# A change to a kernel

A Trainium2 kernel in raw Bass. Each change is traced through the code before it is run; then its result is given, and at the end why.

## The inputs

From the reference program:

~~~python
D_MODEL = 2048
BATCH = 1
SEQ = 512
DEPTH = 1
N_META = 16
RMS_EPS = 1e-6
HEAD_DIM = 128
ATT_Q_HEADS = 8
ATT_KV_HEADS = 2
ATT_GROUP = ATT_Q_HEADS // ATT_KV_HEADS
WINDOW = 128
ATT_BLOCK = 128
ROPE_THETA = 500000.0
ROPE_DIM = HEAD_DIM // 4
HGRN_HEADS = 8
HGRN_DK = 128
HGRN_DV = 128
HGRN_CHUNK = 64
ATT_WIDTH = ATT_Q_HEADS * HEAD_DIM
HGRN_WIDTH = HGRN_HEADS * HGRN_DV
MIX_WIDTH = ATT_WIDTH + HGRN_WIDTH
Q_COLS = ATT_Q_HEADS * HEAD_DIM
KV_COLS = ATT_KV_HEADS * HEAD_DIM
HK = HGRN_HEADS * HGRN_DK
HV = HGRN_HEADS * HGRN_DV
IN_SPLITS = [Q_COLS, KV_COLS, KV_COLS, HK, HK, HV, HV]
IN_COLS = sum(IN_SPLITS)
PEER_HEADS = 8
PEER_NKEYS = 128
PEER_N = PEER_NKEYS * PEER_NKEYS
PEER_DKEY = 256
PEER_DHALF = PEER_DKEY // 2
PEER_TOPK = 16
PEER_TOKEN_BLOCK = 128
kernel_name = "hymba_swa_sink_hgrn2_peer_block"
_drawn_inputs = setup_inputs
def setup_inputs(seed: int = 0) -> dict:
    key = jax.random.key(seed)
    ks = jax.random.split(key, 16)
    f32 = jnp.float32
    def nrm(k, shape, scale):
        return jax.random.normal(k, shape, f32) * scale
    return {
        "x": nrm(ks[0], (BATCH, SEQ, D_MODEL), 1.0),
        "meta_tokens": nrm(ks[1], (N_META, D_MODEL), 1.0),
        "hgrn_lb_logits": nrm(ks[2], (DEPTH + 1, HK), 0.5),
        "ln_mix_g": 1.0 + nrm(ks[3], (DEPTH, D_MODEL), 0.02),
        "w_in": nrm(ks[4], (DEPTH, D_MODEL, IN_COLS), D_MODEL ** -0.5),
        "q_norm_g": 1.0 + nrm(ks[5], (DEPTH, HEAD_DIM), 0.02),
        "k_norm_g": 1.0 + nrm(ks[6], (DEPTH, HEAD_DIM), 0.02),
        "attn_sinks": nrm(ks[7], (DEPTH, ATT_Q_HEADS), 0.5),
        "hgrn_norm_g": 1.0 + nrm(ks[8], (DEPTH, HV), 0.02),
        "w_out": nrm(ks[9], (DEPTH, MIX_WIDTH, D_MODEL), MIX_WIDTH ** -0.5),
        "ln_ffn_g": 1.0 + nrm(ks[10], (DEPTH, D_MODEL), 0.02),
        "peer_w_q": nrm(ks[11], (DEPTH, D_MODEL, PEER_HEADS * PEER_DKEY), D_MODEL ** -0.5),
        "peer_sub_keys": nrm(ks[12], (DEPTH, PEER_HEADS, 2, PEER_NKEYS, PEER_DHALF), PEER_DHALF ** -0.5),
        "peer_u": nrm(ks[13], (DEPTH, PEER_N, D_MODEL), D_MODEL ** -0.5),
        "peer_v": nrm(ks[14], (DEPTH, PEER_N, D_MODEL), 0.25),
    }
def setup_inputs(seed=0):
    import zlib
    import numpy as np
    out = dict(_drawn_inputs(seed))
    spreads = {}
    factors = {'ln_mix_g': 3.263,
     'q_norm_g': 8.0,
     'k_norm_g': 8.0,
     'attn_sinks': 8.0,
     'hgrn_norm_g': 13.053,
     'ln_ffn_g': 26.136}
    for name, (base, spread) in spreads.items():
        noise = np.random.default_rng([zlib.crc32(name.encode()), seed]).standard_normal(out[name].shape)
        drawn = base * np.exp(spread * noise) if base else spread * noise
        out[name] = __import__('jax').numpy.asarray(drawn.astype(out[name].dtype))
    for name, factor in factors.items():
        out[name] = (out[name] * factor).astype(out[name].dtype)
    return out
~~~

## The kernel

This version passes the check below. Parts that the changes do not touch are left out, as marked.

~~~python
import itertools
from contextlib import ExitStack
import numpy as np
import concourse.bass as bass
from concourse import mybir
ALU = mybir.AluOpType
ACT = mybir.ActivationFunctionType
AX = mybir.AxisListType
F32 = mybir.dt.float32
F32R = mybir.dt.float32r
U32 = mybir.dt.uint32
U8 = mybir.dt.uint8
P = 128
D = 2048
DC = D // P
T = 512
TB = T // P
M = 16
L = M + T
HD = 128
QH, KVH = 8, 2
GROUP = QH // KVH
RH = 8
ROPE = 32
HALF = ROPE // 2
EPS = 1e-6
# ... lines 27 to 31 left out
PH, NK, TOPK = 8, 128, 16
PC = 512
KB = 1024
DENSE_TB = 3
TD = DENSE_TB * P
BASE = 16512
class Count:
    def __init__(self, eng, sem):
        self.eng, self.sem, self.n, self.reg, self.per = eng, sem, 0, None, 0
    def up(self, ins):
        ins.then_inc(self.sem, 1)
        self.n += 1
    def link(self, ins):
        self.up(ins)
        self.wait()
    def wait(self):
        self.eng.wait_ge(self.sem, self.n if self.reg is None else self.reg * self.per + self.n)
    def enter(self, reg, per):
        self.reg, self.per, self.start = reg, per, self.n
    def leave(self, trips):
        assert self.n - self.start == self.per, (self.n - self.start, self.per)
        self.n = self.start + trips * self.per
        self.reg = None
class Place:
    def __init__(self, nc):
        self.nc = nc
# ... lines 58 to 61 left out
def inverse_root(dve, link, out, square, root, spare):
    link(dve.reciprocal(out, root))
    link(dve.tensor_tensor(spare, out, out, ALU.mult))
    link(dve.tensor_tensor(spare, spare, square, ALU.mult))
    link(dve.tensor_scalar(spare, spare, -0.5, 1.5, ALU.mult, ALU.add))
    link(dve.tensor_tensor(out, out, spare, ALU.mult))
def norm_rows(nc, tag, tiles, scaled_tiles, meta, gain, parts, columns, ident, place, kb, stream,
              loads, consts=None, sums=None, pool_first=None, pool_last=None):
    n = len(tiles) + (meta is not None)
    hi, lo = parts
    used = []
    with ExitStack() as ctx:
        def sem(name):
            used.append(ctx.enter_context(nc.semaphore(f"{tag}_{name}")))
            return used[-1]
        loaded = [sem(f"loaded{i}") for i in range(n)] if sums is None else []
        summed, summed_too, meaned, rooted = sem("summed"), sem("summed_too"), sem("meaned"), sem("rooted")
        scaled, turned, high, low = sem("scaled"), sem("turned"), sem("high"), sem("low")
        meta_turned, meta_whole_ready, meta_high = (sem("meta_turned"), sem("meta_whole_ready"),
                                                    sem("meta_high"))
        chain = sem("chain")
        stat = place(f"{tag}_stat", [P, 4, 8], F32, kb)
# ... lines 84 to 86 left out
        banks = [ctx.enter_context(nc.psum_tensor(f"{tag}_bank{b}", [P, TB, P], F32)) for b in range(NORM_BANKS)]
# ... lines 88 to 96 left out
        def _(act):
            act.wait_ge(chain, 1)
            if sums is None:
                count = 0
                for i, (rows, m, at) in enumerate(sources()):
# ... lines 102 to 104 left out
                    if count:
                        act.wait_ge(summed, count)
                    act.activation(squares[0][0:m, :], rows, ACT.Square,
                                   accum_out=stat[0:m, 0, at:at + 1]).then_inc(summed, 1)
                    count += 1
            act.wait_ge(meaned, 1)
            act.activation(stat[:, 2, 0:n], stat[:, 1, 0:n], ACT.Sqrt).then_inc(rooted, 1)
            stream.split_first_high(act)
            for c in range(DC):
                act.wait_ge(turned, c + 1)
                act.activation(columns(hi, c), banks[c % NORM_BANKS][:, :, :], ACT.Copy,
                               scale=gain[:, c:c + 1]).then_inc(high, 1)
            if meta is not None:
                act.wait_ge(meta_whole_ready, 1)
                act.copy(hi[:, :, 0:M], meta_whole[:, :, :]).then_inc(meta_high, 1)
# ... lines 120 to 127 left out
        def _(dve):
# ... lines 129 to 132 left out
            if sums is None:
                for i, (rows, m, at) in enumerate(sources()):
                    if at == by_dve:
                        dve.wait_ge(loaded[i], 16)
                        dve.scalar_tensor_tensor(squares[1][:, :], rows, 1.0, rows, ALU.mult, ALU.mult,
                                                 accum_out=stat[:, 0, at:at + 1]).then_inc(summed_too, 1)
                dve.wait_ge(summed, n - 1)
# ... lines 140 to 142 left out
            dve.tensor_scalar(stat[:, 1, 0:n], stat[:, 0, 0:n], 1.0 / D, EPS,
                              ALU.mult, ALU.add).then_inc(meaned, 1)
            dve.wait_ge(rooted, 1)
# ... lines 146 to 149 left out
            if meta is not None:
                dve.tensor_scalar(meta, meta, stat[0:M, 3, TB:TB + 1], None, ALU.mult).then_inc(scaled, 1)
            for c in range(DC):
                dve.wait_ge(high, c + 1)
                dve.scalar_tensor_tensor(columns(lo, c), banks[c % NORM_BANKS][:, :, :], gain[:, c:c + 1],
                                         columns(hi, c).bitcast(F32), ALU.mult, ALU.subtract)\
                    .then_inc(low, 1)
# ... lines 157 to 165 left out
        def _(pe):
            if consts:
                pe.wait_ge(*consts)
            def turn(tb, c):
                return pe.transpose(banks[c % NORM_BANKS][:, tb, :], scaled_tiles[tb][:, c * P:(c + 1) * P],
                                    ident[:, :])
            for tb in range(TB):
                pe.wait_ge(scaled, tb + 1)
                for c in range(NORM_BANKS):
                    last = turn(tb, c)
                    if tb == TB - 1:
                        last.then_inc(turned, 1)
            if meta is not None:
                pe.wait_ge(scaled, n)
                for c in range(DC):
                    last = pe.transpose(meta_bank[:, c, :], meta[:, c * P:(c + 1) * P], ident[0:M, 0:M])
                last.then_inc(meta_turned, 1)
            for c in range(NORM_BANKS, DC):
                pe.wait_ge(low, c - NORM_BANKS + 1)
                for tb in range(TB):
                    last = turn(tb, c)
                last.then_inc(turned, 1)
    return used
NORM_BANKS = 6
SPAN = 2
STEPS = DC // SPAN
# ... lines 192 to 203 stand in the diff
    def load(self, sp, p, g, ahead=False):
        if not ahead:
            sp.wait_ge(self.low, p * self.steps + (g - RAW + 1))
        sp.dma_start(self.raw[:, g % RAW], self.src[p, :, g * self.span:(g + 1) * self.span, :])\
            .then_inc(self.loaded[g % RAW], 16)
    def load_start(self, sp):
        for g in range(RAW):
            self.load(sp, 0, g, ahead=True)
    def load_rest(self, sp, pieces):
        for g in range(RAW, self.steps):
            self.load(sp, 0, g)
        with sp.Fori(1, pieces) as p:
            for g in range(self.steps):
                self.load(sp, p, g)
    def split_high(self, act, p, g):
        act.wait_ge(self.loaded[g % RAW], p * (16 * self.steps // RAW) + 16 * (g // RAW + 1))
        act.wait_ge(self.used, p * self.steps + (g + 1))
        act.copy(self.hi[:, g % 2], self.raw[:, g % RAW]).then_inc(self.high, 1)
    def split_first_high(self, act):
        for g in range(2):
            act.wait_ge(self.loaded[g], 16)
            act.copy(self.hi[:, g], self.raw[:, g]).then_inc(self.high, 1)
# ... lines 226 to 228 left out
    def split_low(self, eng, p, g):
        eng.wait_ge(self.high, p * self.steps + (g + 1))
        eng.tensor_tensor(self.lo[:, g % 2], self.raw[:, g % RAW], self.hi[:, g % 2].bitcast(F32),
                          ALU.subtract).then_inc(self.low, 1)
    def split_low_rest(self, eng, pieces):
        for g in range(2, self.steps):
            self.split_low(eng, 0, g)
        with eng.Fori(1, pieces) as p:
# ... lines 237 to 240 left out
    def await_step(self, pe, p, g):
        pe.wait_ge(self.low, p * self.steps + (g + 1))
    def release(self, ins):
        ins.then_inc(self.used, 1)
    def await_piece(self, eng, p):
        eng.wait_ge(self.used, p * self.steps + (self.steps + 2))
    def parts(self, g, c):
        return self.hi[:, g % 2, c], self.lo[:, g % 2, c]
def product(pe, out, left, right, first, last):
    pe.matmul(out, left[0], right[0], start=first, stop=False)
    pe.matmul(out, left[1], right[0], start=False, stop=False)
    return pe.matmul(out, left[0], right[1], start=False, stop=last)
META_PIECES, PLAIN_PIECES, TURNED_PIECES = 3, 4, 4
NAT_PIECES = META_PIECES + PLAIN_PIECES
# ... lines 255 to 258 left out
KV_PIECE, HI_PIECE, Q_PIECE, HG_PIECE = 0, 1, 3, 5
def project(nc, place, kb, stream, hn, nat, nat_meta, meta_row, turned, cst, spent):
# ... lines 261 to 263 left out
    with ExitStack() as ctx:
        def sem(name):
            used.append(ctx.enter_context(nc.semaphore(f"proj_{name}")))
            return used[-1]
        unit_done = sem("unit_done")
        even_free, odd_free, meta_free = sem("even_free"), sem("odd_free"), sem("meta_free")
        meta_turned, meta_kept, waited = sem("meta_turned"), sem("meta_kept"), sem("waited")
        banks = [ctx.enter_context(nc.psum_tensor(f"proj_bank{b}", [P, PC], F32)) for b in range(4)]
        meta_bank = ctx.enter_context(nc.psum_tensor("proj_meta", [P, PC], F32))
        turn_bank = ctx.enter_context(nc.psum_tensor("proj_turn", [P, 4, M], F32))
        squared, meaned, rooted = sem("squared"), sem("meaned"), sem("rooted")
        opened, chain, gated = sem("opened"), sem("chain"), sem("gated")
# ... lines 276 to 279 left out
        stat = place("proj_stat", [P, KVH, 4, TB * qk + 1], F32, kb + 12.75)
# ... lines 281 to 283 left out
        def gates(k):
# ... lines 285 to 298 left out
        def _(pe):
# ... lines 300 to 315 left out
            def natural(p, with_meta):
                for g in range(STEPS):
                    stream.await_step(pe, p, g)
                    for s in range(SPAN):
                        c = g * SPAN + s
                        w = stream.parts(g, s)
                        for tb in range(TB):
# ... lines 323 to 326 left out
                            if c == DC - 1 and tb < TB - 1:
                                last.then_inc(unit_done, 1)
# ... lines 329 to 335 left out
            def turned_piece(p, with_meta, turn_last):
                for g in range(STEPS):
                    stream.await_step(pe, p, g)
                    for s in range(SPAN):
                        c = g * SPAN + s
                        w = stream.parts(g, s)
                        for cb in range(4):
# ... lines 343 to 347 left out
                            if c == DC - 1 and cb < 3:
                                last.then_inc(unit_done, 1)
# ... lines 350 to 360 left out
        def _(dve):
            dve.sem_inc(even_free, 2)
            link = Count(dve, chain).link
            def empty_natural(p):
                for tb in (0, 2):
                    dve.wait_ge(unit_done, p * 3 + (tb + 1))
                    dve.tensor_copy(nat[:, p, tb, :], banks[tb][:, :]).then_inc(even_free, 1)
            def empty_turned(p):
                for cb in (0, 2):
                    dve.wait_ge(unit_done, p * 3 + (cb + 1))
                    dve.tensor_copy(turned[:, p * 4 + (cb - 4 * NAT_PIECES), M:L], banks[cb][:, :])\
                        .then_inc(even_free, 1)
            def queries_and_keys(g):
# ... lines 374 to 378 left out
                dve.wait_ge(squared, g + 1)
# ... lines 380 to 383 left out
                dve.tensor_scalar(stat[:, g, 1, :], stat[:, g, 0, :], 1.0 / HD, EPS,
                                  ALU.mult, ALU.add).then_inc(meaned, 1)
                dve.wait_ge(rooted, g + 1)
# ... lines 387 to 412 left out
            for k in range(4):
# ... lines 414 to 416 left out
                dve.tensor_tensor(gates(k), gates(k), gain.to_broadcast([P, 2, PC]), ALU.mult)\
                    .then_inc(gated, 1)
            for p in range(NAT_PIECES, GATE_PIECE):
                empty_turned(p)
            for k in range(4):
                dve.wait_ge(opened, k + 5)
                pair = query[:, 2 * k:2 * k + 2, :]
                dve.tensor_tensor(pair, pair, sigmoids[:, k], ALU.mult).then_inc(gated, 1)
# ... lines 425 to 428 left out
        def _(act):
# ... lines 430 to 492 left out
            def openings(which, step):
                k = step - 1
                if k == 0:
                    emptied(p_of_openings[which] - 1)
                    if which:
                        act.wait_ge(gated, 4)
# ... lines 499 to 516 left out
            act.wait_ge(gated, 8)
# ... lines 518 to 526 left out
def attend(nc, place, kb, nat, nat_meta, mix, cst, load_keep, spent):
    pairs = GROUP * TB // 2
    qk = GROUP + 1
    with ExitStack() as ctx:
        def sem(name):
            return ctx.enter_context(nc.semaphore(f"att_{name}"))
# ... lines 533 to 541 left out
        chain = sem("chain")
        turned, turned_out, key_out = sem("turned"), sem("turned_out"), sem("key_out")
        scores_done, scores_free, soft_ready = sem("scores_done"), sem("scores_free"), sem("soft_ready")
        exp_done, probs_turned, probs_out = sem("exp_done"), sem("probs_turned"), sem("probs_out")
        out_done, out_free = sem("out_done"), sem("out_free")
# ... lines 547 to 562 left out
        def _(act):
            for g in range(KVH):
                for k in range(qk):
                    act.wait_ge(turned, g * qk + k + 1)
                    if k == 0:
                        act.wait_ge(out_done, g * pairs + 1)
# ... lines 569 to 572 left out
                for s in range(pairs + 1):
# ... lines 574 to 584 left out
                    if s:
                        r = s - 1
                        act.wait_ge(probs_turned, g * pairs + r + 1)
                        if r >= 2:
                            act.wait_ge(out_done, g * pairs + r)
# ... lines 590 to 592 left out
        def _(dve):
# ... lines 594 to 596 left out
            for g in range(KVH):
                dve.wait_ge(turned, g * qk + qk)
                dve.wait_ge(out_done, g * pairs + 1)
                link(dve.tensor_copy(sinks[:, :], cst["sinks"][:, pl(g * GROUP, GROUP)]))
                dve.tensor_copy(kT[:, 0:M], t_bank[:, 0, 0:M]).then_inc(key_out, 1)
                for s in range(pairs + 2):
# ... lines 603 to 622 left out
                    if s >= 2:
                        r = s - 2
                        h, a = where(r)
                        dve.wait_ge(out_done, g * pairs + r + 2)
# ... lines 627 to 631 left out
        def _(pe):
            ident = cst["ident"]
            pe.sem_inc(out_done, 1)
            for g in range(KVH):
                for k in range(qk):
# ... lines 637 to 644 left out
                    last.then_inc(turned, 1)
                pe.wait_ge(turned_out, (g + 1) * qk)
                pe.wait_ge(key_out, g + 1)
                for s in range(pairs + 2):
# ... lines 649 to 679 left out
                    if s >= 2:
# ... lines 681 to 685 left out
                        value = pl(g * HD + KVH * HD, HD)
                        for u in range(2):
                            n = 2 * a + u
                            pe.matmul(o_bank[b][:, u, :], probsT[:, b, u, P:BAND],
                                      nat[:, KV_PIECE, n, value], start=True, stop=False)
                            if n:
                                pe.matmul(o_bank[b][:, u, :], probsT[:, b, u, 0:P],
                                          nat[:, KV_PIECE, n - 1, value], start=False, stop=False)
                            last = pe.matmul(o_bank[b][:, u, :], probsT_meta[:, b, u, :],
                                             nat_meta[:, KV_PIECE, value], start=False, stop=True)
                        last.then_inc(out_done, 1)
def rotate(dve, link, x1, x2, a, b, cos, sin):
    dve.tensor_tensor(a, x1, sin, ALU.mult)
    link(dve.tensor_tensor(b, x2, sin, ALU.mult))
    dve.tensor_tensor(x1, x1, cos, ALU.mult)
    link(dve.tensor_tensor(x2, x2, cos, ALU.mult))
    dve.tensor_tensor(x1, x1, b, ALU.subtract)
    link(dve.tensor_tensor(x2, x2, a, ALU.add))
# ... lines 704 to 710 stand in the diff
            return ctx.enter_context(nc.semaphore(f"rec_{name}"))
        def bank(name, shape):
            return ctx.enter_context(nc.psum_tensor(f"rec_{name}", shape, F32))
        keys = place("rec_keys", [P, RH, L], F32, kb)
        logs = place("rec_logs", [P, RH, L], F32, kb + 16.5)
# ... lines 716 to 718 left out
        scores = [place(f"rec_scores{b}", [P, TB, P], F32, at) for b, at in enumerate((kb + 45, spare_kb))]
        q_in = [place(f"rec_q_in{b}", [P, T], F32, at) for b, at in enumerate((kb + 47, spare_kb + 2))]
        k_out = place("rec_k_out", [P, L], F32, kb + 49)
        gap_out = place("rec_gap_out", [P, L], F32, kb + 51.5)
        k_now = place("rec_k_now", [P, T], F32, kb + 54)
        grown = place("rec_grown", [P, T], F32, kb + 56)
        k_outT = place("rec_k_outT", [P, TB, HD], F32, kb + 58)
# ... lines 726 to 732 stand in the diff
        opened, logged, bounds, summed = sem("opened"), sem("logged"), sem("bounds"), sem("summed")
        gap_ready, decay_ready, half_ready = sem("gap_ready"), sem("decay_ready"), sem("half_ready")
        gram_done, gram_out, copied = sem("gram_done"), sem("gram_out"), sem("k_now_copied")
# ... lines 736 to 743 stand in the diff
        o_bank = bank("o", [P, TB, HD])
        block = ctx.enter_context(nc.Block())
        def value(h, c):
            return nat[:, value_piece(h), c, pl(value_column(h), HD)]
        def value_piece(h):
            return h // 4 + HI_PIECE
        def value_column(h):
            return (h % 4) * HD
        def by_pairs(eng, head):
            for h in range(2):
                head(h, h)
            with eng.Fori(1, RH // 2 - 1) as i:
                for b in range(2):
                    head(i * 2 + b, b)
            for h in range(RH - 2, RH):
                head(h, h % 2)
        def turn(b, l):
            return (LEVELS * b + l) % 2
        def split(ap, l):
# ... lines 763 to 769 stand in the diff
            pool.wait_ge(keys_ready, 1)
            pool.wait_ge(summed, 1)
            def head(h, hb):
                b_real = logs[:, h, M:L]
                def gap(l):
                    m = P >> (l + 1)
                    b, d = split(b_real, l), split(gaps[:, turn(hb, l), :], l)
# ... lines 777 to 790 left out
            by_pairs(pool, head)
        @block.scalar
        def _(act):
            act.sem_inc(decay_ready, 2)
            act.sem_inc(edge_ready, 1)
            act.sem_inc(out_copied, 1)
# ... lines 797 to 808 left out
            act.wait_ge(summed, 1)
            def copy_out(h):
                act.wait_ge(out_done, h + (OUT_AHEAD + 1))
                for tb in range(TB):
                    act.activation(squares[:, :], o_bank[:, tb, :], ACT.Square,
                                   accum_out=stat[:, 0, tb, pl(h, 1)]).then_inc(squared, 1)
                    act.wait_ge(squared, h * TB + (tb + 1))
                act.copy(mix[:, :, pl(h * HD + QH * HD, HD)], o_bank[:, :, :])\
                    .then_inc(out_copied, 1)
            def head(h, hb):
# ... lines 819 to 828 left out
                for l in range(LEVELS):
                    b = turn(hb, l)
# ... lines 831 to 836 left out
                        act.copy(k_outT[:, 0:TB - 1, :], k_bank[:, 0:TB - 1, :])
                        act.copy(k_outT[0:M, TB - 1, :], k_bank[0:M, TB - 1, :])\
                            .then_inc(k_turned_out, 1)
                    if l == 4 and later:
# ... lines 841 to 848 stand in the diff
            pe.sem_inc(gram_done, GRAM_AHEAD)
            pe.sem_inc(out_done, OUT_AHEAD)
            def outputs(h, hb):
                pe.wait_ge(gram_out, h * grams + (grams + 1))
                pe.wait_ge(in_out_ready, h * 2 + 2)
                pe.wait_ge(state_ready, h * TB + TB)
                pe.wait_ge(out_copied, h + 1)
# ... lines 856 to 859 left out
                last.then_inc(out_done, 1)
            def head(h, hb):
# ... lines 862 to 902 left out
        def _(dve):
# ... lines 904 to 924 left out
            last.then_inc(summed, 1)
            dve.wait_ge(summed, 1)
# ... lines 927 to 934 left out
            def head(h, hb):
# ... lines 936 to 958 left out
                dve.wait_ge(out_done, h + 1)
# ... lines 960 to 964 left out
                for l in range(2, LEVELS):
                    half(l)
                    pick(l - 2)
                    if l == 4:
                        dve.wait_ge(update_done, h + 1)
                        dve.wait_ge(out_done, h + (OUT_AHEAD))
                        dve.tensor_copy(state[:, 0, :], u_bank[:, TB - 1, :])\
                            .then_inc(state_ready, 1)
                        for c in range(TB - 1):
                            dve.wait_ge(state_ready, h * TB + (c + 1))
                            dve.scalar_tensor_tensor(state[:, c + 1, :], state[:, c, :],
                                                     grown[:, (c + 1) * P - 1:(c + 1) * P],
                                                     u_bank[:, c, :], ALU.mult, ALU.add)\
                                .then_inc(state_ready, 1)
                if not isinstance(h, int) or h < RH - 1:
                    gap_to_end(h + 1)
                pick(LEVELS - 2)
# ... lines 982 to 1003 stand in the diff
            return ctx.enter_context(nc.semaphore(f"out_{name}"))
# ... lines 1005 to 1010 stand in the diff
        block = ctx.enter_context(nc.Block())
        @block.sync
        def _(sp):
            sp.wait_ge(turned, DC)
            sp.dma_start(h[:, :, :], x.rearrange("(b p) d -> p b d", p=P)).then_inc(x_loaded, 16)
            stream.load_rest(sp, OUT_PIECES)
            next_loads(sp)
        @block.gpsimd
        def _(pool):
            stream.split_first_low(pool)
            stream.split_low_rest(pool, OUT_PIECES)
# ... lines 1022 to 1056 stand in the diff
                act.activation(squares[:, :], h[:, tb, pl(p * PC, PC)], ACT.Square,
                               accum_out=sums[:, tb, pl(p, 1)]).then_inc(squared, 1)
# ... lines 1059 to 1064 stand in the diff
                    if 1 <= g <= TB:
                        square(p - 1, g - 1)
            for tb in range(TB):
                square(OUT_PIECES - 1, tb)
# ... lines 1069 to 1078 stand in the diff
                    if tb < TB - 1:
                        dve.wait_ge(unit_done, p * (TB - 1) + (tb + 1))
                    else:
                        stream.await_piece(dve, p)
                    cols = h[:, tb, pl(p * PC, PC)]
                    dve.tensor_tensor(cols, cols, banks[tb][:, :], ALU.add).then_inc(added, 1)
# ... lines 1085 to 1088 left out
def route(nc, place, kb, stream, xT, picks, cst, plain_stored):
    with ExitStack() as ctx:
        def sem(name):
            return ctx.enter_context(nc.semaphore(f"route_{name}"))
# ... lines 1093 to 1107 left out
        chain, scores_used, shifted, exp_done = (sem("chain"), sem("scores_used"), sem("shifted"),
# ... lines 1109 to 1125 left out
        def _(pool):
# ... lines 1127 to 1133 left out
            def head(m, s, first):
# ... lines 1135 to 1143 left out
        def _(pe):
# ... lines 1145 to 1155 left out
            def head(m, s, first):
                for g in range(QSTEPS):
                    stream.await_step(pe, m, g)
# ... lines 1159 to 1174 left out
        def _(act):
# ... lines 1176 to 1181 left out
            def head(m, s, first, last=False):
# ... lines 1183 to 1207 left out
        def _(dve):
# ... lines 1209 to 1212 left out
            def top16(rows, rests, values, places):
                take_wait()
                for part in range(2):
                    cols = slice(8 * part, 8 * part + 8)
                    src = rows if part == 0 else rests
# ... lines 1218 to 1235 left out
            def head(m, s, first):
# ... lines 1237 to 1284 left out
            gates = picks[2][:, :, :].rearrange("p b (h n) -> p b h n", n=TOPK)
# ... lines 1286 to 1295 left out
SLOTS, SLOT_TOKENS = 4, 4
TABLE_TOKENS = 64
PARTS = TD // TABLE_TOKENS
def gate_table(nc, place, stages, stored, hot, picks, picksT, table, cst, at_turned, sparse):
    run = SLOTS * SLOT_TOKENS
    slots_of_part = TABLE_TOKENS // SLOT_TOKENS
    with ExitStack() as ctx:
        def sem(name):
            return ctx.enter_context(nc.semaphore(f"table_{name}"))
        turned, turned_out = sem("turned"), sem("turned_out")
        gated, picks_kept = sem("gated"), sem("picks_kept")
# ... lines 1307 to 1311 left out
        banks = [ctx.enter_context(nc.psum_tensor(f"table_b{b}", [P, SLOT_TOKENS, NK], F32))
# ... lines 1313 to 1345 left out
            dve.tensor_copy(sparse["gates"][:, :], picks[2][:, last, :]).then_inc(picks_kept, 1)
# ... lines 1347 to 1394 left out
HALF_D = D // 2
# ... lines 1396 to 1401 left out
RAW_SLOTS, ROW_SLOTS, NOW = 4, 4, 4
SPLITS = (("v", 0), ("u", 2), ("u", 3), ("v", 1), ("u", 4), ("v", 2), ("v", 3), ("u", 5))
def experts(nc, place, h, xT, raw, loaded, loads, table, table_stored, out, sparse):
    xh, xl = xT
    load_u, load_v = loads
    with ExitStack() as ctx:
        def sem(name):
            return ctx.enter_context(nc.semaphore(f"exp_{name}"))
# ... lines 1410 to 1415 left out
        gates = place("exp_gates", [P, 2, TD], F32, 192)
# ... lines 1417 to 1422 left out
        high, low = sem("high"), sem("low")
# ... lines 1424 to 1460 left out
        def _(sp):
# ... lines 1462 to 1482 left out
            for dc in range(D // PC):
                cols = slice(dc * PC, (dc + 1) * PC)
                sp.wait_ge(o_out, (MACROS - 1) * units + DENSE_TB * (dc + 1))
                sp.dma_start(columns[:, 0:DENSE_TB, cols], h[:, 0:DENSE_TB, cols]).then_inc(stored, 16)
# ... lines 1487 to 1490 left out
        def _(pool):
            def macro(m, kind):
                for t in range(TASKS):
                    slot, turn, place_now = t % ROW_SLOTS, t // (2 * NOW), t // 2 % NOW
                    if t % (2 * NOW) == 0:
                        pool.tensor_copy(now[:, turn, :],
                                         sparse["experts"][:, pl(pick(m, kind, t), NOW)]).then_inc(now_ready, 1)
                        pool.wait_ge(now_ready, m * 2 + (turn + 1))
# ... lines 1499 to 1506 left out
        def _(pe):
            def u_step(m, key):
# ... lines 1509 to 1512 left out
                for c in range(DC):
                    if c % (DC // 2) == 0:
                        if isinstance(m, int) and m == 0 and key == 0:
                            pe.wait_ge(low, c // (DC // 2) + 1)
                        else:
                            pe.wait_ge(low, m * CHUNKS + (chunk + c // (DC // 2)))
# ... lines 1519 to 1523 left out
            def v_step(m, dc):
                chunk = RAW_SLOTS + 1 + chunk_of(m, (0, 3, 5, 6)[dc], 0)
                for key in range(KEYS_OF_MACRO):
                    if key % 2 == 0:
                        pe.wait_ge(low, m * CHUNKS + (chunk + key // 2))
                    if dc == 0:
                        pe.wait_ge(a_split, m * KEYS_OF_MACRO + (key + 1))
                    for tb in range(DENSE_TB):
                        bank = o_bank[dc % 2 * DENSE_TB + tb]
                        tokens = slice(tb * P, (tb + 1) * P)
# ... lines 1534 to 1590 left out
        def _(dve):
            def low_part(kind, which, half, slot, n):
                dve.wait_ge(high, n)
                dve.tensor_tensor(part(ul if kind == "u" else vl, kind, which, half), raw[:, slot, :],
                                  part(uh if kind == "u" else vh, kind, which, half).bitcast(F32),
                                  ALU.subtract).then_inc(low, 1)
# ... lines 1597 to 1601 left out
            def task(m, kind, t):
# ... lines 1603 to 1608 left out
                else:
                    sums = h[:, TB - 1, half * HALF_D:(half + 1) * HALF_D]
# ... lines 1611 to 1615 left out
            def add_out(m, dc):
                for tb in range(DENSE_TB):
                    dve.wait_ge(o_done, m * units + (dc * DENSE_TB + tb + 1))
                    sums = h[:, tb, dc * PC:(dc + 1) * PC]
# ... lines 1620 to 1648 left out
                dve.tensor_tensor(weights[:, :], weights[:, :], sparse["gates"][:, :], ALU.mult)\
# ... lines 1650 to 1680 left out
def build(nc, a, out):
    place = Place(nc)
    h = place("h", [P, TB, D], F32, 0)
    mix = place("mix", [P, TB, D], F32, 0)
    hn = [place("hn_high", [P, DC, L], F32R, 0), place("hn_low", [P, DC, L], F32R, 33)]
    w_in = Stream(nc, "w_in", place, 66, a["w_in"])
    nat = place("nat", [P, NAT_PIECES, TB, PC], F32, 98)
# ... lines 1688 to 1694 stand in the diff
    xT = [place("x_high", [P, TB, DC, P], F32R, 64), place("x_low", [P, TB, DC, P], F32R, 96)]
    gain_row = place("ln_ffn_row", [P, D], F32, 177)
    plain_rows = place("plain_rows", [P, D], F32, 185)
    scaled_rows = place("scaled_rows", [P, TB, D], F32, 144)
    plain_table = nc.dram_tensor("plain_rows_table", [P, D], F32, kind="Internal").ap()
    w_q = Stream(nc, "w_q", place, 32, a["w_q"], QSPAN)
# ... lines 1701 to 1708 left out
    sparse = {
        "experts": place("sparse_experts", [P, P], U32, 198),
        "gates": place("sparse_gates", [P, P], F32, 198.5),
# ... lines 1712 to 1718 left out
    cst, kb = {}, 193.0
    early, late = [], []
    for name, shape, dtype in CONSTANTS:
        cst[name] = place(f"c_{name}", shape, dtype, kb)
        kb += -(-int(np.prod(shape[1:])) * mybir.dt.size(dtype) // 4) * 4 / KB
        src = a[name].partition_broadcast(P) if name in ROWS else a[name]
# ... lines 1725 to 1730 left out
    sums = place("row_sums", [P, TB, OUT_PIECES], F32, kb + 1)
# ... lines 1732 to 1736 left out
    def load_early(sp):
        for dst, src in early:
            sp.dma_start(dst[:], src).then_inc(early_in, 16)
    def load_late(sp):
        w_in.load_start(sp)
        for dst, src in late:
            sp.dma_start(dst[:], src).then_inc(late_in, 16)
# ... lines 1744 to 1762 left out
        for tb in range(TB):
            sp.dma_start(x_rows[:, tb, :], a["x"][tb * P:(tb + 1) * P, :]).then_inc(loaded[1 + tb], 16)
        load_late(sp)
    rows = [x_rows[:, tb, :] for tb in range(TB)]
    spent = norm_rows(nc, "mixnorm", rows, rows, meta_rows[:, :], cst["ln_mix"], hn,
                      lambda part, c: part[:, c, M:L].rearrange("p (b t) -> p b t", t=P), cst["ident"],
# ... lines 1769 to 1776 stand in the diff
    route(nc, place, 136, w_q, xT, picks, cst, plain_stored)
    def load_u(sp, key, half, slot):
        sp.dma_start(raw[:, slot, :], a["u"][key, :, half * HALF_D:(half + 1) * HALF_D])\
            .then_inc(raw_in[slot], 16)
# ... lines 1781 to 1790 left out
CONSTANTS = [
    ("ident", [P, P], F32), ("iota", [P, P], F32), ("ln_mix", [P, DC], F32), ("ln_ffn", [P, DC], F32),
    ("cos", [P, TB, HALF], F32), ("sin", [P, TB, HALF], F32),
    ("meta_cos", [M, HALF], F32), ("meta_sin", [M, HALF], F32),
    ("mask", [P, 2, KEYS], F32), ("qk_gain", [P, GROUP + 1, HD], F32),
    ("sinks", [P, QH], F32),
    ("lb_logits", [P, 2, RH], F32), ("hgrn_gain", [P, RH * HD], F32),
]
ROWS = ("iota", "qk_gain", "sinks", "keep", "hgrn_gain")
def turn_rows(w, pieces, cols):
    return w.reshape(DC, P, pieces, cols).transpose(2, 1, 0, 3)
# ... lines 1802 to 1838 left out
~~~

## The check

Each version is built for the chip and then run in the instruction-level simulator with its race detector on. The run must end, and the outputs must be finite and agree with the reference within bounds. A version can fail by a data race, a semaphore race, a deadlock, NaN or inf, wrong values, a read of memory that it has not written, or a refusal by the build. The simulator fills memory that was never written with NaN and refuses most reads of bytes that still belong to an earlier tile.

## Change 1, to the kernel above

~~~diff
--- before.py
+++ after.py
@@ -192,12 +192,13 @@
 QSPAN, QSTEPS = 2 * SPAN, STEPS // 2
 RAW = 4
 class Stream:
-    def __init__(self, nc, tag, place, kb, src, span=SPAN):
+    def __init__(self, nc, tag, place, kb, src, span=SPAN, parts_kb=None):
         self.src, self.span, self.steps = src, span, DC // span
         cols = PC * SPAN // span
         self.raw = place(f"{tag}_raw", [P, RAW, span, cols], F32, kb)
-        self.hi = place(f"{tag}_hi", [P, 2, span, cols], F32R, kb + 16)
-        self.lo = place(f"{tag}_lo", [P, 2, span, cols], F32R, kb + 24)
+        parts_kb = kb + 16 if parts_kb is None else parts_kb
+        self.hi = place(f"{tag}_hi", [P, 2, span, cols], F32R, parts_kb)
+        self.lo = place(f"{tag}_lo", [P, 2, span, cols], F32R, parts_kb + 8)
         self.loaded = [nc.alloc_semaphore(f"{tag}_loaded{i}") for i in range(RAW)]
         self.high, self.low, self.used = (nc.alloc_semaphore(f"{tag}_{name}")
                                           for name in ("high", "low", "used"))
@@ -704,7 +705,7 @@
 GRAM_BANKS = 3
 GRAM_AHEAD, OUT_AHEAD, HALF_AHEAD = 2, 2, 2
 HEAD_HALVES = slice(0, RH // 2), slice(RH // 2, RH)
-def recur(nc, place, kb, spare_kb, nat, nat_meta, turned, mix, cst, stream):
+def recur(nc, place, kb, spare_kb, nat, nat_meta, turned, mix, cst, stream, stat):
     grams = LEVELS + 1
     with ExitStack() as ctx:
         def sem(name):
@@ -726,7 +727,6 @@
         state = place("rec_state", [P, TB, HD], F32, kb + 60)
         lb = place("rec_lb", [P, 2, RH], F32, kb + 62)
         diff = place("rec_diff", [P, RH], F32, kb + 62.25)
-        stat = place("rec_stat", [P, 4, TB, RH], F32, kb + 62.5)
         squares = place("rec_squares", [P, HD], F32, kb + 63)
         query, gate = turned[:, 0:RH, :], turned[:, RH:2 * RH, :]
         apart, bounded = sem("apart"), sem("bounded")
@@ -736,8 +736,7 @@
         out_gap, edge_ready = sem("out_gap"), sem("edge_ready")
         in_out_ready, k_turned, k_turned_out = sem("in_out"), sem("k_turned"), sem("k_turned_out")
         update_done, state_ready = sem("update_done"), sem("state_ready")
-        out_done, out_copied, mix_ready = sem("out_done"), sem("out_copied"), sem("mix_ready")
-        squared, meaned, rooted = sem("squared"), sem("meaned"), sem("rooted")
+        out_done, out_copied, squared = sem("out_done"), sem("out_copied"), sem("squared")
         waited, pool_waited, keys_ready = sem("waited"), sem("pool_waited"), sem("keys_ready")
         g_bank = [bank(f"g{b}", [P, TB, P]) for b in range(GRAM_BANKS)]
         k_bank, u_bank = bank("k", [P, TB, P]), bank("u", [P, TB, HD])
@@ -763,7 +762,7 @@
             return ap.rearrange("p (n s m) -> p n s m", s=2, m=P >> (l + 1))
         @block.sync
         def _(sp):
-            sp.wait_ge(squared, TB * RH)
+            sp.wait_ge(summed, 1)
             stream.load_start(sp)
         @block.gpsimd
         def _(pool):
@@ -841,8 +840,6 @@
                         copy_out(h - 1)
             by_pairs(act, head)
             copy_out(RH - 1)
-            act.wait_ge(meaned, 1)
-            act.activation(stat[:, 2], stat[:, 1], ACT.Sqrt).then_inc(rooted, 1)
         @block.tensor
         def _(pe):
             ident = cst["ident"]
@@ -982,22 +979,10 @@
                 pick(LEVELS - 1)
             gap_to_end(0)
             by_pairs(dve, head)
-            outs = mix[:, :, QH * HD:].rearrange("p t (j h d) -> p t j h d", j=2, d=HD)
-            gates = nat[:, HG_PIECE:HG_PIECE + 2, :, :].rearrange("p j t (h d) -> p j t h d", d=HD)
-            dve.wait_ge(squared, TB * RH)
-            dve.tensor_scalar(stat[:, 1], stat[:, 0], 1.0 / HD, EPS, ALU.mult, ALU.add)\
-                .then_inc(meaned, 1)
-            dve.wait_ge(rooted, 1)
-            tail = Count(dve, mix_ready)
-            inverse_root(dve, tail.link, stat[:, 3], stat[:, 1], stat[:, 2], stat[:, 0])
-            dve.wait_ge(out_copied, RH + 1)
-            for tb in range(TB):
-                for h in range(RH):
-                    head = outs[:, tb, h // 4, h % 4, :]
-                    dve.scalar_tensor_tensor(head, head, stat[:, 3, tb, h:h + 1],
-                                             gates[:, h // 4, tb, h % 4, :], ALU.mult, ALU.mult)
 OUT_PIECES = D // PC
-def mix_out(nc, place, stream, mix, mixT, h, x, cst, sums, next_loads):
+AHEAD = DC // 2
+TURN_AFTER = {1: (8, 10), 2: (10, 13), 3: (13, 16)}
+def mix_out(nc, place, stream, mix, mixT, h, x, cst, sums, next_loads, nat, stat):
     hi, lo = mixT
     with ExitStack() as ctx:
         def sem(name):
@@ -1005,6 +990,7 @@
         turned, high, low = sem("turned"), sem("high"), sem("low")
         x_loaded, unit_done, added = sem("x_loaded"), sem("unit_done"), sem("added")
         squared = sem("squared")
+        meaned, rooted, chain, gated = sem("meaned"), sem("rooted"), sem("chain"), sem("gated")
         squares = place("out_squares", [P, PC], F32, 130)
         t_bank = [ctx.enter_context(nc.psum_tensor(f"out_t{b}", [P, TB, P], F32)) for b in range(4)]
         banks = [ctx.enter_context(nc.psum_tensor(f"out_bank{b}", [P, PC], F32)) for b in range(4)]
@@ -1022,35 +1008,51 @@
         @block.tensor
         def _(pe):
             stream.start_free(pe)
-            for c in range(DC):
+            def turn(c):
                 if c >= 4:
                     pe.wait_ge(low, c - 3)
+                if c >= AHEAD:
+                    pe.wait_ge(gated, c - AHEAD + 1)
                 for tb in range(TB):
                     last = pe.transpose(t_bank[c % 4][:, tb, :], mix[:, tb, c * P:(c + 1) * P],
                                         cst["ident"][:, :])
                 last.then_inc(turned, 1)
-            pe.wait_ge(low, DC)
-            with pe.Fori(0, OUT_PIECES) as p:
+            def step(p, g, first):
+                stream.await_step(pe, p, g)
+                for s in range(SPAN):
+                    c = g * SPAN + s
+                    if first:
+                        pe.wait_ge(low, c + 1)
+                    for tb in range(TB):
+                        if c == 0:
+                            pe.wait_ge(added, p * TB + (tb + 1))
+                        tokens = slice(tb * P, (tb + 1) * P)
+                        last = product(pe, banks[tb][:, :], (hi[:, c, tokens], lo[:, c, tokens]),
+                                       stream.parts(g, s), c == 0, c == DC - 1)
+                        if c == DC - 1 and tb < TB - 1:
+                            last.then_inc(unit_done, 1)
+                stream.release(last)
+            for c in range(AHEAD):
+                turn(c)
+            for g in range(STEPS):
+                step(0, g, True)
+                for c in range(*TURN_AFTER.get(g, (0, 0))):
+                    turn(c)
+            with pe.Fori(1, OUT_PIECES) as p:
                 for g in range(STEPS):
-                    stream.await_step(pe, p, g)
-                    for s in range(SPAN):
-                        c = g * SPAN + s
-                        for tb in range(TB):
-                            if c == 0:
-                                pe.wait_ge(added, p * TB + (tb + 1))
-                            tokens = slice(tb * P, (tb + 1) * P)
-                            last = product(pe, banks[tb][:, :], (hi[:, c, tokens], lo[:, c, tokens]),
-                                           stream.parts(g, s), c == 0, c == DC - 1)
-                            if c == DC - 1 and tb < TB - 1:
-                                last.then_inc(unit_done, 1)
-                    stream.release(last)
+                    step(p, g, False)
         @block.scalar
         def _(act):
             stream.split_first_high(act)
-            for c in range(DC):
+            def high_part(c):
                 act.wait_ge(turned, c + 1)
                 act.copy(hi[:, c, :], t_bank[c % 4][:, :, :].rearrange("p b t -> p (b t)"))\
                     .then_inc(high, 1)
+            for c in range(AHEAD):
+                high_part(c)
+                if c == 1:
+                    act.wait_ge(meaned, 1)
+                    act.activation(stat[:, 2], stat[:, 1], ACT.Sqrt).then_inc(rooted, 1)
             def square(p, tb):
                 act.wait_ge(added, p * TB + (TB + tb + 1))
                 act.wait_ge(squared, p * TB + (tb + 1))
@@ -1059,6 +1061,8 @@
             act.sem_inc(squared, 1)
             for g in range(2, STEPS):
                 stream.split_high(act, 0, g)
+                for c in range(*TURN_AFTER.get(g - 2, (0, 0))):
+                    high_part(c)
             with act.Fori(1, OUT_PIECES) as p:
                 for g in range(STEPS):
                     stream.split_high(act, p, g)
@@ -1069,10 +1073,26 @@
         @block.vector
         def _(dve):
             dve.sem_inc(added, TB)
-            for c in range(DC):
+            def low_part(c):
                 dve.wait_ge(high, c + 1)
                 dve.tensor_tensor(lo[:, c, :], t_bank[c % 4][:, :, :].rearrange("p b t -> p (b t)"),
                                   hi[:, c, :].bitcast(F32), ALU.subtract).then_inc(low, 1)
+            dve.tensor_scalar(stat[:, 1], stat[:, 0], 1.0 / HD, EPS, ALU.mult, ALU.add)\
+                .then_inc(meaned, 1)
+            for c in range(AHEAD):
+                low_part(c)
+            dve.wait_ge(rooted, 1)
+            inverse_root(dve, Count(dve, chain).link, stat[:, 3], stat[:, 1], stat[:, 2], stat[:, 0])
+            outs = mix[:, :, QH * HD:].rearrange("p t (j h d) -> p t j h d", j=2, d=HD)
+            gates = nat[:, HG_PIECE:HG_PIECE + 2, :, :].rearrange("p j t (h d) -> p j t h d", d=HD)
+            for k in range(RH):
+                for tb in range(TB):
+                    head = outs[:, tb, k // 4, k % 4, :]
+                    last = dve.scalar_tensor_tensor(head, head, stat[:, 3, tb, k:k + 1],
+                                                    gates[:, k // 4, tb, k % 4, :], ALU.mult, ALU.mult)
+                last.then_inc(gated, 1)
+            for c in range(AHEAD, DC):
+                low_part(c)
             dve.wait_ge(x_loaded, 16)
             with dve.Fori(0, OUT_PIECES) as p:
                 for tb in range(TB):
@@ -1688,7 +1708,8 @@
     nat_meta = place("nat_meta", [M, META_PIECES, PC], F32, 154)
     turned = place("turned", [P, 2 * RH, L], F32, 160)
     mixT = [place("mixT_high", [P, DC, T], F32R, 66), place("mixT_low", [P, DC, T], F32R, 98)]
-    w_out = Stream(nc, "w_out", place, 160, a["w_out"])
+    w_out = Stream(nc, "w_out", place, 176.5, a["w_out"], parts_kb=160)
+    head_stat = place("rec_stat", [P, 4, TB, RH], F32, 133)
     x_rows = place("x_rows", [P, TB, D], F32, 98)
     meta_rows = place("meta_rows", [M, D], F32, 130)
     mask_wide = place("level_mask_wide", [P, LEVELS, P], F32, 176)
@@ -1769,8 +1790,9 @@
                       place, 138, w_in, load_rows, (early_in, 16 * len(early)), pool_first=narrow_mask)
     spent = project(nc, place, 176.5, w_in, hn, nat, nat_meta, meta_row, turned, cst, spent)
     attend(nc, place, 33, nat, nat_meta, mix, cst, load_keep, spent)
-    recur(nc, place, 32, 98, nat, nat_meta, turned, mix, cst, w_out)
-    mix_out(nc, place, w_out, mix, mixT, h, a["x"], cst, sums, w_q.load_start)
+    recur(nc, place, 32, 98, nat, nat_meta, turned, mix, cst, w_out, head_stat)
+    mix_out(nc, place, w_out, mix, mixT, h, a["x"], cst, sums, w_q.load_start,
+            nat, head_stat)
     norm_rows(nc, "ffnnorm", [h[:, tb, :] for tb in range(TB)], [scaled_rows[:, tb, :] for tb in range(TB)],
               None, cst["ln_ffn"], xT, lambda part, c: part[:, :, c, :], cst["ident"], place, 136, w_q,
               load_keys, sums=sums, pool_last=plain)
~~~

### Trace

1. The diff in order.
   - `Stream` gains `parts_kb`, so hi/lo can lie apart from raw.
   - `recur` takes `stat` from outside, drops semaphores `mix_ready`, `meaned`, `rooted`, and its sync queue waits `summed` 1 where it waited `squared` TB*RH.
   - `recur` loses the Sqrt on scalar, and the mean, inverse root and gating on vector.
   - `mix_out` gains `AHEAD` = 8, `TURN_AFTER`, four semaphores, and arguments `nat`, `stat`.
   - Its tensor queue interleaves `turn(c)` with `step(0, g)`; scalar interleaves `high_part` with `split_high`; vector does the inverse root and gating between low parts 7 and 8.
   - `build` moves w_out raw to 176.5 and parts to 160, and puts `head_stat` at 133.

2. Addresses. w_out raw is 4*2*512*4 bytes = 16 KiB, so 176.5 to 192.5; hi is 160 to 168 and lo 168 to 176. `turned` is 16*528*4 = 33 KiB, 160 to 193: the queries `turned[:, 0:8]` fill 160 to 176.5, the gates 176.5 to 193. The raw loads issued in `recur` thus land only on the gate half. hi and lo land on queries, but are first written in `mix_out`, in a later block.

3. Is a gate still read after `summed` reaches 1? The recurrence gets `logs` from the gates before the sums, and the last of that group does `last.then_inc(summed, 1)`. The reads of `gate` and the `keys_ready` increment stand in lines left out. No fault can be based on them; some uncertainty remains.

4. `head_stat` is 4*4*8*4 = 512 bytes, 133 to 133.5. `nat` piece 4 covers 130 to 138, a query piece. In `recur`, `value` reads pieces 1 and 2 only. In `mix_out`, `squares` is 130 to 132, `mixT` low is 98 to 130, and the gates of pieces 5 and 6 are 138 to 154. Nothing printed overlaps the statistics. Row 0 is written by `accum_out=stat[:, 0, tb, pl(h, 1)]` for every h and tb before `mix_out` reads it.

5. Do the removed waits on `squared` and `out_copied` leave vector reading early? Scalar itself waits `squared` after each Square, and the readers have moved past the end of the `recur` block. In the old code the final gating writes of vector carried no increment and the tensor queue of `mix_out` read `mix` at once, so the block end carried that order already. Closed.

6. Gating columns. Head k sits at column 1024 + 128k, which is chunk c = 8 + k. `turn(c)` waits `gated >= c - 7`, so turn(8) needs 1 and turn(15) needs 8. The increment is on the last of four vector instructions of each head. The columns match. `x` is loaded into h, which shares 0 to 32 with `mix`, only after `turned` 16, when every chunk has been transposed.

7. The statistics chain. `meaned` precedes Sqrt, Sqrt precedes `rooted`, then `inverse_root` links each step and ends with a link. The Sqrt sits after `high_part(1)`, which needs only turn(0) and turn(1), so it cannot block. All operands are SBUF fp32. Closed.

8. The three queues in piece 0, by hand. Tensor: turn(0) to turn(7), where turn(7) waits `low` 4; vector supplies low parts 0 to 7. Step 0 uses chunks 0 and 1; step 1 uses 2 and 3; then turn(8) (`low` 5, `gated` 1) and turn(9) (`low` 6, `gated` 2). Step 2, then turn(10), turn(11), turn(12), waiting `low` 7, 8, 9. Step 3, then turn(13), turn(14), turn(15), waiting `low` 10, 11, 12.

9. Scalar after high parts 0 to 7: g=2 does `split_high(0, 2)` with no high part (key 0 is absent). It needs the release of step 0, which comes. g=3 does `split_high(0, 3)`, then high parts 8 and 9, for key 1. g=4 does `split_high(0, 4)` first, and only afterwards high parts 10, 11, 12. g=5 brings 13, 14, 15.

10. What does `split_high(0, 4)` wait for? `act.wait_ge(self.loaded[g % RAW], ... 16 * (g // RAW + 1))` gives `loaded[0] >= 32`. `load_start` issues g = 0 to 3, one load per slot, leaving `loaded[0]` at 16. The second 16 comes from `load(sp, 0, 4)`, the first of `load_rest`.

11. Who issues `load_rest`? The sync queue of `mix_out`, whose lines the diff leaves alone: `sp.wait_ge(turned, DC)`, then the x load, then `stream.load_rest(sp, OUT_PIECES)`. So load 4 is not issued until `turned` is 16.

12. Can `turned` reach 16 without it? turn(13) waits `low` 10, that is low part 9, from high part 9: available. turn(13) brings `turned` to 14. turn(14) waits `low >= 11`, that is `low_part(10)`, which waits `high >= 11`, that is `high_part(10)`. Scalar holds `high_part(10)` behind `split_high(0, 4)`. That waits for load 4, which waits for `turned` 16, which needs turn(14). The cycle closes: scalar, sync, tensor, vector.

13. Is there another source? Slot 0 is incremented only by `load`, and `next_loads` comes after `load_rest` and uses w_q's semaphores. The pool queue's `split_low` for g=4 waits for the same scalar copy. `turned` stops at 14, `high` at 10, `low` at 10, `loaded[0]` at 16. The old code finished all 16 chunks on scalar before any `split_high`, so the wait on `turned` was harmless there; here the order is reversed.

14. Weighing. The cycle is independent of timing, since every member is an in-order queue blocked on a value that none can supply. The possible earlier race on the gate half (step 3) rests on unprinted lines and is weaker. The forecast is that execution reaches `mix_out` and stops for ever in its first piece, reported as a deadlock.

Verdict before the run: it deadlocks (chance of passing: 3 in 100).

### Result

The version deadlocked.

~~~text
DeadlockException: Deadlock detected!
simulate(): machine quiescent with 15 timeline(s) still parked — deadlock:
  Core 0: SP waits for PE, PE waits for DVE, DVE waits for ACT, ACT waits for SP.
  The program has branches, so an instruction said to be still to come may never run.
  Core 0: SP is stuck at I-5568 (DMACopy, kernel.py:1001): out_turned (Sem200) is 14 and must be >= 16. PE I-5903 (Matmult, kernel.
~~~

## Trying a fix

Step 12 found this cycle. The message's `SP` is stuck at the x load with `out_turned` 14 instead of 16; `PE`, `DVE`, `ACT` and `SP` are its four queues. The message is cut at I-5903. The remaining piece-0 weight loads must precede `sp.wait_ge(turned, DC)`.

~~~diff
--- before.py
+++ after.py
@@ -998,7 +998,11 @@
         @block.sync
         def _(sp):
+            for g in range(RAW, STEPS):
+                stream.load(sp, 0, g)
             sp.wait_ge(turned, DC)
             sp.dma_start(h[:, :, :], x.rearrange("(b p) d -> p b d", p=P)).then_inc(x_loaded, 16)
-            stream.load_rest(sp, OUT_PIECES)
+            with sp.Fori(1, OUT_PIECES) as p:
+                for g in range(STEPS):
+                    stream.load(sp, p, g)
             next_loads(sp)
         @block.gpsimd
~~~

Loads 4 to 7 wait only for stream `low` 1 to 4, which steps 0 and 1 make possible. Scalar then passes `split_high(0, 4)` and supplies `high_part(10)`, so `turned` reaches 16. The x load stays behind every transpose, and piece 1 stays behind the x load, so the adds can proceed. Counts per slot are unchanged. The remaining risk is a fault in the later part that the deadlock hid, or an unprinted reader; both seem small. Chance of passing: 88 in 100.

The patched version passed the check.

The run confirms that the cycle is gone in the simulator; a chip was not tried. The patch cures the fault, and the four loads do not hold back the x load with their waits, as the stream's `low` 4 is reached before `turned` 16. "The remaining piece-0 weight loads must precede" is too strong: load 4 alone has to, or `TURN_AFTER` could bring all eight late chunks after step 1, with less interleaving. Neither was run.

## Why change 1 failed

The rule comes from the code: a queue runs in order, so an increment placed behind a wait cannot help to satisfy it. Before the change, ACT finished all 16 high parts before any `split_high`, so the final count never depended on a load issued behind it. A chip would very likely hang too (not run); the Trainium skill's page Debugging Trainium Hangs lists unsatisfiable semaphore waits as a cause.

The trace in hindsight. The forecast was right. Step 12 decided it, on the waits in steps 10 and 11; the values 14, 10, 10 and 16 in step 13 recount correctly.

Step 5 is false in "read `mix` at once" for the gated columns: they start at chunk 8, and the old `turn` of chunk 8 first waited `low` >= 5. So its inference about the block end is weaker than stated.

Step 4 is false in "Nothing printed overlaps the statistics": `nat` piece 4 and `meta_rows` (8 KiB from 130) both cover 133. Both belong to earlier phases.

Step 3 rested on left-out gate reads. The patched version keeps the early raw load and passed, which settles that doubt for the simulator only.

To carry over. When work that ran before a loop is interleaved into it, follow the other queues' waits on that work's counts. Check whether anything the loop needs before the counted work is done, here the fifth weight load, is issued only behind such a wait.
